# A change to a kernel

A Trainium2 kernel in raw Bass. Each change is traced through the code before it is run; then its result is given, and at the end why.

## The inputs

From the reference program:

~~~python
D_MODEL = 1024
BATCH = 1
SEQ = 512
DEPTH = 2
DEC_BATCH = 8
DEC_SEQ = 8
PAST_LEN = 1024
PAGE_SIZE = 128
N_EVEN = (DEPTH + 1) // 2
N_ODD = DEPTH // 2
ATT_HEADS = 8
HEAD_DIM = 64
ATT_WIDTH = ATT_HEADS * HEAD_DIM
MOBA_BLOCK = 256
MOBA_TOPK = 3
Q_BLOCK = 128
LRU_WIDTH = 512
LRU_BLOCKS = 8
LRU_BLOCK_DIM = LRU_WIDTH // LRU_BLOCKS
LRU_C = 8.0
CONV_W = 4
EVEN_IN = 3 * ATT_WIDTH + 2 * LRU_WIDTH
EVEN_MIX = ATT_WIDTH + LRU_WIDTH
SSD_INNER = 2 * D_MODEL
SSD_HEAD_DIM = 64
SSD_HEADS = SSD_INNER // SSD_HEAD_DIM
SSD_GROUPS = 8
SSD_HPG = SSD_HEADS // SSD_GROUPS
SSD_STATE = 128
SSD_CHUNK = 128
SSD_CONV_DIM = SSD_INNER + 2 * SSD_GROUPS * SSD_STATE
SSD_IN = SSD_INNER + SSD_CONV_DIM + SSD_HEADS
D_FF = 2816
N_EXPERTS = 8
TOP_K = 2
D_FF_EXPERT = 1408
DN_ALPHA = (2 * DEPTH) ** 0.25
DN_BETA = (8 * DEPTH) ** -0.25
LN_EPS = 1e-5
RMS_EPS = 1e-6
kernel_name = 'moba_rglru_ssd_hybrid_step'
F32 = jnp.float32
~~~

The reference program's inputs, by name, type and shape:

~~~text
x_prompt: float32 [1, 512, 1024]
x_sample: float32 [8, 8, 1024]
cache_k: float32 [1, 80, 128, 8, 64]
cache_v: float32 [1, 80, 128, 8, 64]
page_table: int32 [8, 8]
state_lru_h: float32 [1, 8, 512]
state_lru_conv: float32 [1, 8, 3, 512]
state_ssm: float32 [1, 8, 32, 64, 128]
state_ssd_conv: float32 [1, 8, 3, 4096]
w_in_even: float32 [1, 1024, 2560]
lru_conv_w: float32 [1, 4, 512]
lru_conv_b: float32 [1, 512]
lru_w_a: float32 [1, 8, 64, 64]
lru_b_a: float32 [1, 8, 64]
lru_w_x: float32 [1, 8, 64, 64]
lru_b_x: float32 [1, 8, 64]
lru_lambda: float32 [1, 8, 64]
w_out_even: float32 [1, 1024, 1024]
ssd_w_in: float32 [1, 1024, 6176]
ssd_conv_w: float32 [1, 4, 4096]
ssd_conv_b: float32 [1, 4096]
ssd_dt_bias: float32 [1, 32]
ssd_a_log: float32 [1, 32]
ssd_d: float32 [1, 32]
ssd_norm_g: float32 [1, 2048]
ssd_w_out: float32 [1, 2048, 1024]
ffn_w1: float32 [1, 1024, 2816]
ffn_w3: float32 [1, 1024, 2816]
ffn_w2: float32 [1, 2816, 1024]
moe_router: float32 [1, 1024, 8]
moe_w1: float32 [1, 8, 1024, 1408]
moe_w3: float32 [1, 8, 1024, 1408]
moe_w2: float32 [1, 8, 1408, 1024]
ln_mix_g: float32 [2, 1024]
ln_mix_b: float32 [2, 1024]
ln_ffn_g: float32 [2, 1024]
ln_ffn_b: float32 [2, 1024]
~~~

## The kernel

This version passes the check below. Parts that the changes do not touch are left out, as marked.

~~~python
from contextlib import ExitStack
import numpy as np
# ... lines 3 to 8 stand in the diff
AX = mybir.AxisListType.X
ds = bass.ds
P = 128
D = 1024
KD = D // P
SEQ, DEC_B, DEC_T = 512, 8, 8
NS = DEC_B * DEC_T
T = SEQ + NS
HALF = T // 2
NCH = SEQ // P
# ... lines 19 to 21 left out
HEADS, HD = 8, 64
# ... lines 23 to 30 left out
SG, SH, SN = 8, 32, 128
# ... lines 32 to 35 left out
NE, FE, FET = 8, 1408, 1408 // P
ALPHA = float(4 ** 0.25)
LN_EPS, RMS_EPS = 1e-5, 1e-6
NEG = -1e30
# ... lines 40 to 46 stand in the diff
C_L4 = C_L3 + FT
C_XBC = C_L4 + KD
C_DT = C_XBC + XBC // 2
C_Z = C_DT + 1
# ... lines 51 to 56 stand in the diff
    def __call__(self, ins):
        ins.then_inc(self.sem, 1)
        self.n += 1
        self.eng.wait_ge(self.sem, self.n + self.turn)
    def enter(self, i, per):
        self.per, self.n0, self.turn = per, self.n, i * per
    def leave(self, turns):
        assert self.n - self.n0 == self.per
        self.n, self.turn = self.n0 + turns * self.per, 0
def build(nc, I, O):
    ctx = ExitStack()
    with ctx:
        def sb(name, shape, dt=F32):
            return ctx.enter_context(nc.sbuf_tensor(name, shape, dt))
        def sem(name):
            return ctx.enter_context(nc.semaphore(name))
        ring = sb("ring", [P, SLOTS, KMAX, CW])
        xT = sb("xT", [P, KD, T])
# ... lines 75 to 80 left out
        ident = sb("ident", [P, P])
        ones = sb("ones", [P, P])
# ... lines 83 to 85 left out
        seq_maskT = sb("seq_maskT", [NS, NS])
        expand = sb("expand", [NS, 4, P])
        of_seq = sb("of_seq", [NS, DEC_B])
        run_row = sb("run_row", [SH, T])
        tri = sb("tri", [P, 8, 8])
        gate_w = sb("gate_w", [P, 2, LT, P])
        router = sb("router", [P, KD, NE])
        dt_par = sb("dt_par", [SH, 4])
# ... lines 94 to 101 stand in the diff
            assert off + n <= ARENA, (off, dims, ARENA)
            v = arena[:, off:off + n]
            if len(dims) == 2:
                return v.rearrange("p (a b) -> p a b", a=dims[0])
# ... lines 106 to 111 stand in the diff
        shist_in = at(21248, SCONV)
        par_in = at(25344, 3, P)
        h0_in = at(25728, 512)
# ... lines 115 to 155 left out
        d_exp = stat[:, 0:XT]
        st_out = at(31072, 2, P)
        z_s = at(18432, 2, T)
# ... lines 159 to 170 stand in the diff
        conv_w_s = par[:, 0, :].rearrange("p (w t) -> p w t", w=CONV_W)
        conv_b_s = par[:, 1, 0:32]
        norm_g = par[:, 1, 32:48]
        ln_g = [par[:, 1, 48:56], par[:, 1, 80:88], par[:, 1, 56:64], par[:, 1, 88:96]]
        ln_b = [par[:, 1, 64:72], par[:, 1, 96:104], par[:, 1, 72:80], par[:, 1, 104:112]]
        conv_w_l = par[:, 2, 0:16].rearrange("p (w t) -> p w t", w=CONV_W)
        conv_b_l = par[:, 2, 16:20]
# ... lines 178 to 203 stand in the diff
        sc_mm, mx_ok, ex_ok, pn_ok, pt_mm, pt_ok, o_mm, o_up = [sem(n) for n in ("sc_mm", "mx_ok", "ex_ok", "pn_ok", "pt_mm", "pt_ok", "o_mm", "o_up")]
# ... lines 205 to 213 stand in the diff
        ss_mm, ss_ok, ss_out = sem("ss_mm"), sem("ss_ok"), sem("ss_out")
# ... lines 215 to 221 stand in the diff
            return w[k0 * P:(k0 + nk) * P, :].rearrange("(k p) n -> p k n", p=P)[:, :, ds(c0, CW)]
        @block.sync
        def _(sp):
            for c in range(NCH):
                sp.dma_start(xin[:, c, :], I["x_prompt"][0, c * P:(c + 1) * P, :]).then_inc(in_x, 16)
            sp.dma_start(xin[0:NS, NCH, :], I["x_sample"].rearrange("b t d -> (b t) d")).then_inc(in_x, 16)
            def load(c, i, parts):
                slot = c % SLOTS
                sp.wait_ge(used, c + 1 + SLOTS * i)
                for dst, src in parts(ring[:, slot]):
                    sp.dma_start(dst, src).then_inc(loaded[slot], 16)
            def pair(w, k0, nk, c0):
                h = nk // 2
                return lambda s: [(s[:, 0:h, :], cols(w, k0, h, c0)), (s[:, h:nk, :], cols(w, k0 + h, nk - h, c0))]
            def up(w1, w3, c0):
                def tile(w):
                    return w.rearrange("(k p) n -> p k n", p=P)[:, :, ds(c0, P)]
                return lambda s: [(s[:, 0:KD, 0:P], tile(w1)), (s[:, 0:KD, P:CW], tile(w3))]
# ... lines 240 to 245 left out
            sp.wait_ge(in_pages, 16)
            sp.wait_ge(lru_end, 1)
            for pr in range(DEC_B // 2):
                for which, cache in ((0, I["cache_k"]), (1, I["cache_v"])):
                    for q in range(4):
                        if which == 1:
                            sp.wait_ge(kt_mm, 4 * (4 * pr + q + 1))
                        elif pr > 0:
                            sp.wait_ge(s_o, 2 * (pr - 1) + q // 2 + 1)
                        for pg in range(QUAD):
                            at_page = (2 * pr + q // 2) * NPAGES + (q % 2) * QUAD + pg
                            page = sp.value_load(pages[0:1, at_page:at_page + 1], min_val=0, max_val=NPOOL - 1)
                            sp.dma_start(kv[q][:, pg, :], cache[0][page].rearrange("t h d -> t (h d)")).then_inc(kv_in[q], 16)
# ... lines 259 to 261 left out
            w1, w3 = I["ffn_w1"][0], I["ffn_w3"][0]
# ... lines 263 to 272 left out
            with sp.Fori(0, XBC // 2 // SLOTS) as i:
                for j in range(SLOTS):
                    load(C_XBC + j, i, pair(w, 0, KD, (i * SLOTS + j) * CW + 2048))
# ... lines 276 to 278 left out
            with sp.Fori(0, XT // 2 // SLOTS) as i:
                for j in range(SLOTS):
                    load(C_Z + j, i, pair(w, 0, KD, (i * SLOTS + j) * CW))
            w = I["ssd_w_out"][0]
# ... lines 283 to 297 stand in the diff
                return ap.rearrange("o (t p) -> (o t) p", p=P)
            ld = pool.dma_start
            ld(par_in[:, 0, :], I["ssd_conv_w"][0].rearrange("w (t p) -> (w t) p", p=P)).then_inc(in_par, 16)
            for lo, name in ((0, "ssd_conv_b"), (32, "ssd_norm_g"), (48, "ln_mix_g"), (64, "ln_mix_b"),
                             (80, "ln_ffn_g"), (96, "ln_ffn_b")):
                src = rowsof(I[name], 0)
                ld(par_in[lo:lo + src.shape[0], 1, :], src).then_inc(in_par, 16)
# ... lines 305 to 316 left out
            pool.memset(ident[:], 0.0)
            pool.memset(ones[:], 1.0)
            pool.memset(qk_mask[:], 0.0)
            pool.memset(sl_mask[:], 0.0)
            pool.memset(seq_mask[:], 0.0)
            pool.memset(seq_maskT[:], 0.0)
            pool.memset(expand[:], 0.0)
# ... lines 324 to 329 stand in the diff
            for hh in range(2):
                for n, name in enumerate(("lru_w_a", "lru_w_x")):
                    src = I[name][0].rearrange("(t h) d e -> h d t e", h=2)[hh]
                    ld(gate_w[64 * hh:64 * hh + 64, n, :, 64 * hh:64 * hh + 64], src).then_inc(in_gatew, 16)
            sel = pool.affine_select
# ... lines 335 to 340 stand in the diff
            sel(out=smt, in_=smt, compare_op=ALU.is_ge, fill=NEG, base=0, pattern=[[-DEC_T, DEC_B], [-1, DEC_T]], channel_multiplier=1)
            sel(out=of_seq[:], in_=of_seq[:], compare_op=ALU.is_ge, fill=0.0, base=0, pattern=[[-DEC_T, DEC_B]], channel_multiplier=1)
            for pr in range(4):
                v = expand[:, pr, :].rearrange("p (b h q) -> p b h q", b=2, h=HEADS)
                sel(out=v, in_=v, compare_op=ALU.not_equal, fill=1.0, base=-2 * DEC_T * pr,
                    pattern=[[-DEC_T, 2], [0, HEADS], [-1, DEC_T]], channel_multiplier=1)
            for e in range(1, NE):
# ... lines 348 to 352 left out
            sel(out=of_seq[:], in_=of_seq[:], compare_op=ALU.is_ge, fill=0.0, base=DEC_T - 1, pattern=[[DEC_T, DEC_B]],
                channel_multiplier=-1).then_inc(const_ok, 1)
# ... lines 355 to 357 left out
            for t_, pn, sn in ((k_tok, "k_prompt", "k_sample"), (v_tok, "v_prompt", "v_sample")):
                dst = O[pn][0, 0].rearrange("(c p) h d -> p c (h d)", p=P)
                st(dst, t_[:, 0:NCH, :]).then_inc(kv_out, 16)
                st(O[sn][0].rearrange("b t h d -> (b t) (h d)"), t_[0:NS, NCH, :]).then_inc(kv_out, 16)
            for g in range(SG):
                for j in range(2):
# ... lines 364 to 366 left out
                    if t == 0:
                        pool.wait_ge(row_ok, 1)
# ... lines 369 to 374 left out
            st(O["ssd_conv_prompt"][0, 0], tail_s[0:HIST, :]).then_inc(tl_out, 16)
            st(O["ssd_conv_sample"][0].rearrange("b t d -> (b t) d"), tail_s[HIST:HIST + DEC_B * HIST, :]).then_inc(tl_out, 16)
            st(O["lru_h_prompt"][0], tail_l[0:1, :]).then_inc(tl_out, 16)
            st(O["lru_h_sample"][0], tail_l[1:9, :]).then_inc(tl_out, 16)
            st(O["lru_conv_prompt"][0, 0], tail_l[9:12, :]).then_inc(tl_out, 16)
            st(O["lru_conv_sample"][0].rearrange("b t d -> (b t) d"), tail_l[12:36, :]).then_inc(tl_out, 16)
# ... lines 381 to 389 left out
            pool.wait_ge(tl_out, 96)
# ... lines 391 to 393 left out
        CHUNKS = [(P, c * P) for c in range(NCH)] + [(NS, SEQ)]
        @block.tensor
        def _(pe):
            mmul, tr = pe.matmul, pe.transpose
            pe.sem_inc(used, SLOTS)
            def unit(stage, n, bank, parts, X, M=P):
                pe.wait_ge(free[stage], n + 1)
                if stage == "l1":
                    pe.wait_ge(free_act1, n + 1)
                total = sum(p[4] for p in parts)
                for s, v, _, _, _ in parts:
                    pe.wait_ge(s, v)
                tiles = 1 if M < P else 2
                for q, (_, _, slot, k0, nk) in enumerate(parts):
                    for j in range(tiles):
                        for k in range(nk):
                            for h in range(2):
                                last = mmul(ps[0:M, bank + 2 * j + h, 0:HALF], slot[:, k, j * P:j * P + M],
                                            X[:, k0 + k, HALF * h:HALF * (h + 1)],
                                            start=(k0 + k == 0), stop=(k0 + k == total - 1))
                    last.then_inc(used, 1)
# ... lines 415 to 570 left out
            for t in range(XT):
                for hh in range(2):
                    sel = ident[0:SH, 2 * t + hh:2 * t + hh + 1].broadcast_to([SH, 64])
# ... lines 574 to 576 left out
            for g in range(SG):
# ... lines 578 to 598 left out
                for j in range(2):
# ... lines 600 to 613 left out
                    for hh in range(2):
                        sel = ident[0:SH, 2 * t + hh:2 * t + hh + 1].broadcast_to([SH, 64])
# ... lines 616 to 618 left out
                    for hh in range(2):
# ... lines 620 to 623 left out
                        sel = ident[0:SH, h:h + 1].broadcast_to([SH, P])
# ... lines 625 to 664 left out
            for n in range(9):
                if n >= 2:
                    pe.wait_ge(tl_up, n - 1)
                for q in range(4):
                    t = 4 * n + q
                    if n < 8:
                        last = tr(ps[0:27, n % 2, q * P:(q + 1) * P], ssd_tail[:, t, :], ident[:])
                    else:
                        last = tr(ps[0:36, n % 2, q * P:(q + 1) * P], lru_tail[:, q, :], ident[:])
                last.then_inc(tl_mm, 1)
            pe.wait_ge(tl_up, 9)
            pe.wait_ge(in_router, 16)
            for c, (m, c0) in enumerate(CHUNKS):
# ... lines 678 to 706 stand in the diff
                    n = 2 * c + hf
                    if n >= 4:
                        pe.wait_ge(out_up, n - 3)
                    for k in range(4):
                        last = tr(ps[0:m, n % 4, k * P:(k + 1) * P], xT[:, 4 * hf + k, c0:c0 + m], ident[:])
                    last.then_inc(out_mm, 1)
        @block.scalar
        def _(act):
            f = act.activation
            link = Chain(act, act_c)
            def banks(b):
                return ps[:, b:b + 2, 0:HALF]
            def halves(v):
                return v.rearrange("p (h n) -> p h n", h=2)
            def layer_norm(n):
                for k in range(KD):
                    act.wait_ge(ln_c, KD * n + k + 1)
                    f(sq[:, k, :], xT[:, k, :], ACT.Square).then_inc(ln_sq, 1)
                act.wait_ge(ln_var, n + 1)
                f(halves(std), banks(2), ACT.Sqrt, bias=eps[:, 0:1], scale=1.0 / D).then_inc(ln_std, 1)
                for k in range(KD):
                    act.wait_ge(ln_n, KD * n + k + 1)
                    f(xT[:, k, :], xT[:, k, :], ACT.Identity, bias=ln_b[n][:, k:k + 1], scale=ln_g[n][:, k:k + 1]).then_inc(ln_out, 1)
            act.wait_ge(const_ok, 1)
            act.wait_ge(p_up, 1)
            act.sem_inc(free_act1, 2)
            def l1(n, j):
                act.wait_ge(used, done("l1", n))
                f(halves(proj[:, ds(2 * n + 1, 1), :].rearrange("p o n -> p (o n)")), banks(4 * (j % 2) + 2), ACT.Copy).then_inc(free_act1, 1)
# ... lines 736 to 741 left out
            f(stat[:, 8:12], stat[:, 4:8], ACT.Exp, scale=-1.0).then_inc(lam_e, 1)
            act.wait_ge(lam_u, 1)
            f(stat[:, 16:20], stat[:, 12:16], ACT.Ln).then_inc(lam_l, 1)
            for t in range(LT):
                act.wait_ge(gr_mm, t + 1)
                f(halves(lru_a[:, t * T:(t + 1) * T]), banks(2 * t), ACT.Sigmoid, bias=b_gate[0][:, t:t + 1]).then_inc(gr_ok, 1)
            for t in range(LT):
                act.wait_ge(gi_mm, t + 1)
                f(halves(lru_i[:, t * T:(t + 1) * T]), banks(2 * t), ACT.Sigmoid, bias=b_gate[1][:, t:t + 1]).then_inc(gi_ok, 1)
            act.wait_ge(la_ok, 1)
            link(f(lru_t[:], lru_a[:], ACT.Tanh, scale=-1.0))
            f(lru_a[:], lru_a[:], ACT.Exp).then_inc(a_ok, 1)
            f(proj[:, 16:20, :], proj[:, 16:20, :], ACT.Gelu_apprx_tanh).then_inc(g_ok, 1)
            act.wait_ge(a2_ok, 1)
            f(lru_t[:], lru_t[:], ACT.Sqrt).then_inc(s_ok, 1)
            act.wait_ge(lru_end, 1)
            for n in range(8):
                act.wait_ge(kvt_tr, n + 1)
                dst = (k_tok if n < 4 else v_tok)
                f(dst[0:NS, NCH, (n % 4) * P:(n % 4 + 1) * P], ps[0:NS, 2 * (n % 4) + 1, 0:P], ACT.Copy).then_inc(kvt_up_a, 1)
# ... lines 762 to 811 left out
            act.sem_inc(free["xb"], 2)
            act.sem_inc(cv_s, 1)
            def raw_out(n, j):
# ... lines 815 to 822 left out
                last.then_inc(free["xb"], 1)
            def conv_silu(n):
                act.wait_ge(cv_y, n + 3)
# ... lines 826 to 828 left out
                last.then_inc(cv_s, 1)
# ... lines 830 to 833 left out
            act.wait_ge(dt_a, 1)
            f(tmpr[0:SH, 2, :], tmpr[0:SH, 1, :], ACT.Exp, scale=-1.0)
            f(dt_par[:, 3:4], dt_par[:, 1:2], ACT.Exp).then_inc(dt_e, 1)
            act.wait_ge(dt_u, 1)
            f(tmpr[0:SH, 1, :], tmpr[0:SH, 3, :], ACT.Ln).then_inc(dt_l, 1)
            act.wait_ge(cs_ok, 1)
            f(rows[0:SH, ECR, :], rows[0:SH, CSR, :], ACT.Exp)
            f(tmpr[0:SH, 0, :], tmpr[0:SH, 0, :], ACT.Exp).then_inc(ec_ok, 1)
            for g in range(SG):
                act.wait_ge(g_mm, g + 1)
                f(b_tok[:, 0:NCH, :].rearrange("p c n -> p (c n)"), ps[:, 2, :], ACT.Copy).then_inc(g_up_a, 1)
                for j in range(2):
                    t = 2 * g + j
                    act.wait_ge(h0_tr, t + 1)
                    f(h0t[:].rearrange("p (u b) n -> p u (b n)", u=2), ps[:, 3:5, :], ACT.Copy).then_inc(h0_up, 1)
                    act.wait_ge(yi_mm, t + 1)
                    f(exs[:, 0:SEQ], ps[:, 6, :], ACT.Copy)
                    f(exs[:, SEQ:T], ps[:, 7, 0:NS], ACT.Copy).then_inc(ex_up, 1)
# ... lines 852 to 859 left out
            act.sem_inc(free["z"], 1)
            act.sem_inc(z_rt, 1)
            def z_unit(i, j):
                n = SLOTS * i + j
                act.wait_ge(used, done("z", n))
                act.wait_ge(z_gate, n + 1)
                f(z_s[:].rearrange("p k (h n) -> p (k h) n", h=2), ps[:, 0:4, 0:HALF], ACT.Silu).then_inc(free["z"], 1)
                act.wait_ge(z_gate, n + 2)
                f(z_q[:], xbc[:, ds(2 * n, 2), :], ACT.Square).then_inc(z_sqd, 1)
                act.wait_ge(z_sum, n + 1)
                act.wait_ge(z_ok, n + 1)
                f(halves(z_r), banks(4), ACT.Sqrt, bias=eps[:, 1:2], scale=1.0 / (2 * P)).then_inc(z_rt, 1)
            with act.Fori(0, XT // 2 // SLOTS) as i:
                for j in range(SLOTS):
                    z_unit(i, j)
# ... lines 875 to 886 stand in the diff
            link = Chain(dve, dve_c)
            tt, tsc, stt, cp = dve.tensor_tensor, dve.tensor_scalar, dve.scalar_tensor_tensor, dve.tensor_copy
            def banks(b):
                return ps[:, b:b + 2, 0:HALF]
            def halves(v):
                return v.rearrange("p (h n) -> p h n", h=2)
            def layer_norm(n):
# ... lines 894 to 896 left out
                for k in range(KD):
                    tt(xT[:, k, :], xT[:, k, :], std[:], ALU.subtract).then_inc(ln_c, 1)
                dve.wait_ge(ln_std, n + 1)
                link(dve.reciprocal(rstd[:], std[:]))
                for k in range(KD):
                    tt(xT[:, k, :], xT[:, k, :], rstd[:], ALU.mult).then_inc(ln_n, 1)
            def residual(stage, n, bank, last=None):
                dve.wait_ge(used, done(stage, n))
                for q in range(2):
                    i = stt(halves(xT[:, 2 * n + q, :]), halves(xT[:, 2 * n + q, :]), ALPHA, banks(bank + 2 * q), ALU.mult, ALU.add)
                i.then_inc(last or free[stage], 1)
            for k in range(KD):
# ... lines 909 to 911 left out
                cp(xT[:, k, SEQ:T], ps[:, b + 1, 0:NS]).then_inc(x_up, 1)
# ... lines 913 to 922 left out
            dve.sem_inc(free["l1"], 2)
            def l1(n, j):
                dve.wait_ge(used, done("l1", n))
                cp(halves(proj[:, ds(2 * n, 1), :].rearrange("p o n -> p (o n)")), banks(4 * (j % 2))).then_inc(free["l1"], 1)
# ... lines 927 to 932 left out
            dve.wait_ge(free["l1"], 12)
# ... lines 934 to 994 left out
            for n in range(8):
                dve.wait_ge(kvt_tr, n + 1)
                dst = (k_tok if n < 4 else v_tok)
# ... lines 998 to 1026 left out
            for pr in range(DEC_B // 2):
# ... lines 1028 to 1062 left out
                for hh in range(2):
                    r = 64 * hh
                    for b2 in range(2):
                        c0 = SEQ + DEC_T * (2 * pr + b2)
# ... lines 1067 to 1070 left out
            dve.sem_inc(free["l2"], 2)
# ... lines 1072 to 1075 left out
            dve.sem_inc(free["l3"], 2)
# ... lines 1077 to 1085 left out
            dve.sem_inc(free["l4"], 2)
# ... lines 1087 to 1155 left out
            for g in range(SG):
# ... lines 1157 to 1167 left out
                tt(b_seq[0:NS], ps[0:NS, 1, P:2 * P].unsqueeze(1).broadcast_to([NS, DEC_B, P]),
                   of_seq[:].unsqueeze(2).broadcast_to([NS, DEC_B, P]), ALU.mult).then_inc(g_up, 1)
# ... lines 1170 to 1176 left out
                dve.sem_inc(st_up, 1)
                for j in range(2):
# ... lines 1179 to 1190 left out
                    tt(xbc[:, t, P:T], xbc[:, t, P:T], t_buf[:, P:T], ALU.add).then_inc(y_ok, 1)
# ... lines 1192 to 1194 left out
                    tt(v, v, ps[:, 4:6, :], ALU.add).then_inc(ss_ok, 1)
# ... lines 1196 to 1198 left out
            dve.sem_inc(z_gate, 1)
            dve.sem_inc(z_ok, 1)
            def z_unit(i, j):
                n = SLOTS * i + j
                v = xbc[:, ds(2 * n, 2), :]
                dve.wait_ge(free["z"], n + 2)
# ... lines 1205 to 1217 left out
            dve.sem_inc(free["l6"], 2)
            for j in range(KD // 2):
                residual("l6", j, 4 * (j % 2), ln_ready if j == 3 else None)
# ... lines 1221 to 1223 left out
            for n in range(9):
                dve.wait_ge(tl_mm, n + 1)
                if n < 8:
# ... lines 1227 to 1235 stand in the diff
            cp(lg[:, 0:32], ps[:, 4, 0:32])
            link(cp(lg[0:NS, 32:40], ps[0:NS, 4, 32:40]))
            l3 = lg.rearrange("p (c e) -> p c e", c=5)
            gg = g_w[:, 10:90].rearrange("p (u n) -> p u n", u=2)
            gt = g_w[:, 100:140].rearrange("p (c e) -> p c e", c=5)
            rank = g_w[:, 140:180].rearrange("p (c e) -> p c e", c=5)
            sel = g_w[:, 180:220].rearrange("p (c e) -> p c e", c=5)
# ... lines 1243 to 1252 left out
            for r in range(2):
                link(tsc(sel, rank, float(r), None, ALU.is_equal))
                link(tt(sel, sel, l3, ALU.mult))
                link(dve.tensor_reduce(best[r], sel, AX, ALU.add))
            tt(g_w[:, 5:10], best[1], best[0], ALU.subtract).then_inc(rt_d, 1)
            dve.wait_ge(rt_e, 1)
            link(tsc(best[0], g_w[:, 0:5], 1.0, None, ALU.add))
# ... lines 1260 to 1298 stand in the diff
                m = CHUNKS[n // 2][0]
                cp(y_out[0:m, n // 2, 512 * (n % 2):512 * (n % 2) + 512], ps[0:m, n % 4, :]).then_inc(out_up, 1)
_INS = ["x_prompt", "x_sample", "cache_k", "cache_v", "page_table", "state_lru_h", "state_lru_conv", "state_ssm",
# ... lines 1302 to 1304 left out
_OUTS = [("y_prompt", (1, SEQ, D)), ("y_sample", (DEC_B, DEC_T, D)),
# ... lines 1306 to 1311 left out
def kernel(**inputs):
# ... lines 1313 to 1315 left out
    arrays, I, O = {}, {}, {}
    for name in _INS:
        a = np.ascontiguousarray(inputs[name])
        arrays["in_" + name] = a
        I[name] = nc.dram_tensor("in_" + name, a.shape, mybir.dt.from_np(a.dtype), kind="ExternalInput").ap()
    for name, shape in _OUTS:
        O[name] = nc.dram_tensor("out_" + name, shape, F32, kind="ExternalOutput").ap()
# ... lines 1323 to 1325 left out
~~~

## The check

Each version is built for the chip and then run in the instruction-level simulator with its race detector on. The run must end, and the outputs must be finite and agree with the reference within bounds. A version can fail by a data race, a semaphore race, a deadlock, NaN or inf, wrong values, a read of memory that it has not written, or a refusal by the build. The simulator fills memory that was never written with NaN and refuses most reads of bytes that still belong to an earlier tile.

## Change 1, to the kernel above

~~~diff
--- before.py
+++ after.py
@@ -3,6 +3,7 @@
 import concourse.bass as bass
 from concourse import mybir
 F32 = mybir.dt.float32
+F32R = mybir.dt.float32r
 I32 = mybir.dt.int32
 ALU = mybir.AluOpType
 ACT = mybir.ActivationFunctionType
@@ -40,7 +41,10 @@
 SLOTS = 4
 KMAX = 11
 CW = 2 * P
-MOE_SLOTS = 5
+RAW = 3
+CAP = 192
+RMAX = 13
+BIG = 4096.0
 C_L1 = 0
 C_L2 = C_L1 + 10
 C_L3 = C_L2 + KD // 2
@@ -51,6 +55,7 @@
 C_L6 = C_Z + XT // 2
 C_MOE = C_L6 + KD
 PER_E = FET + KD // 2
+TILES = 2 * PER_E
 class Chain:
     def __init__(self, eng, sem):
         self.eng, self.sem, self.n, self.turn = eng, sem, 0, 0
@@ -94,8 +99,13 @@
         eps = sb("eps", [P, 2])
         pages = sb("pages", [1, DEC_B * NPAGES], I32)
         stat = sb("stat", [P, 160])
+        before = sb("before", [P, P])
+        iota_i = sb("iota_i", [P, CAP], I32)
+        expert_of = sb("expert_of", [1, 16], I32)
+        n_rounds = sb("n_rounds", [1, 1], I32)
         ARENA = nc.sbuf_bytes_remaining // 4 - 16
         arena = sb("arena", [P, ARENA])
+        arena_base = nc.sbuf_base - 4 * ARENA
         ps = ctx.enter_context(nc.psum_tensor("ps", [P, 8, 512], F32))
         def at(off, *dims):
             n = int(np.prod(dims))
@@ -106,6 +116,8 @@
             if len(dims) == 3:
                 return v.rearrange("p (a b c) -> p a b c", a=dims[0], b=dims[1])
             return v
+        def split_at(name, off, *dims):
+            return nc.alloc_sbuf_tensor_at(name, [P, *dims], F32R, offset=arena_base + 4 * off)
         proj = at(0, 20, T)
         cat = at(11520, 8, T)
         xin = at(16128, 5, D)
@@ -159,12 +171,22 @@
         z_q = at(19584, 2, T)
         z_r = at(20736, T)
         z_i = at(21312, T)
-        e_hid = at(0, FET, T)
-        yacc = at(6336, KD, T)
-        gb = at(10944, NE, T)
-        slot4 = at(21312, KMAX, CW)
-        g_w = at(24128, 40 * 8 * 3)
-        gT = at(25088, T)
+        xt_h, xt_l = split_at("xt_h", 0, 5, D), split_at("xt_l", 5120, 5, D)
+        xg_h, xg_l = split_at("xg_h", 10240, KD, CAP), split_at("xg_l", 11776, KD, CAP)
+        h_h, h_l = split_at("h_h", 13312, FET, CAP), split_at("h_l", 15424, FET, CAP)
+        yt_h, yt_l = split_at("yt_h", 13312, 2, D), split_at("yt_l", 15360, 2, D)
+        w_h, w_l = split_at("w_h", 17536, RAW, KMAX, P), split_at("w_l", 21760, RAW, KMAX, P)
+        hot = split_at("hot", 25984, 5, CAP)
+        hotT = split_at("hotT", 26944, 2, T)
+        yg = at(28096, KD, CAP)
+        h_s = at(29632, 2, CAP)
+        h_m = at(30016, 2, CAP)
+        slot_of = at(30400, RMAX + 2, 5)
+        gate_of = at(30480, RMAX + 2, 5)
+        iota = at(30560, CAP)
+        gate_now = at(30760, 5)
+        slot_gate = at(30768, 2)
+        g_w = at(24128, 1856)
         tail_s = at(26000, SCONV)
         tail_l = at(30096, 512)
         y_out = at(0, 5, D)
@@ -178,26 +200,26 @@
         b_gate = [par[:, 2, 20:24], par[:, 2, 24:28]]
         lam = par[:, 2, 28:32]
         loaded = [sem(f"loaded{s}") for s in range(SLOTS)]
-        moe_loaded = [sem(f"moe_loaded{s}") for s in range(MOE_SLOTS)]
+        moe_loaded = [sem(f"moe_loaded{s}") for s in range(RAW)]
         used = sem("used")
         in_x, in_par, in_hist = sem("in_x"), sem("in_par"), sem("in_hist")
         in_gatew, in_small, in_router, in_pages = sem("in_gatew"), sem("in_small"), sem("in_router"), sem("in_pages")
         const_ok, pool_c, dve_c, act_c = sem("const_ok"), sem("pool_c"), sem("dve_c"), sem("act_c")
         x_tr, x_up = sem("x_tr"), sem("x_up")
         p_tr, p_up = sem("p_tr"), sem("p_up")
-        stages = ["l1", "l2", "l3", "l4", "xb", "dt", "z", "l6", "eu", "ed"]
+        stages = ["l1", "l2", "l3", "l4", "xb", "dt", "z", "l6"]
         first = dict(l1=C_L1, l2=C_L2, l3=C_L3, l4=C_L4, xb=C_XBC, dt=C_DT, z=C_Z, l6=C_L6)
         per_unit = dict(l4=2, l6=2)
         def done(stage, n):
             return SLOTS + first[stage] + per_unit.get(stage, 1) * (n + 1)
         free = {s: sem(f"free_{s}") for s in stages}
         free_act1 = sem("free_act1")
-        silu_ok = {s: sem(f"silu_{s}") for s in ("l3", "eu")}
+        silu_ok = {s: sem(f"silu_{s}") for s in ("l3",)}
         ln_ready = sem("ln_ready")
         ln_mu, ln_c, ln_sq, ln_var, ln_std, ln_n, ln_out = [sem(f"ln_{n}") for n in ("mu", "c", "sq", "var", "std", "n", "out")]
         uc_ok, gr_mm, gr_ok, gi_mm, gi_ok = [sem(n) for n in ("uc_ok", "gr_mm", "gr_ok", "gi_mm", "gi_ok")]
         lam_e, lam_u, lam_l = sem("lam_e"), sem("lam_u"), sem("lam_l")
-        la_ok, a_ok, a2_ok, s_ok, g_ok, rec_ok = [sem(n) for n in ("la_ok", "a_ok", "a2_ok", "s_ok", "g_ok", "rec_ok")]
+        la_ok, a_ok, a2_ok, s_ok, g_ok = [sem(n) for n in ("la_ok", "a_ok", "a2_ok", "s_ok", "g_ok")]
         lru_end = sem("lru_end")
         kvt_tr, kvt_up, kvt_up_a, kv_out = sem("kvt_tr"), sem("kvt_up"), sem("kvt_up_a"), sem("kv_out")
         qx_ok = sem("qx_ok")
@@ -205,9 +227,9 @@
         kv_in = [sem(f"kv_in{n}") for n in range(4)]
         kt_mm, kt_dve, kt_act, qs_mm = sem("kt_mm"), sem("kt_dve"), sem("kt_act"), sem("qs_mm")
         s_bias, s_ex, s_pn, s_ptm, s_ptu, s_o, s_ou = [sem(n) for n in ("s_bias", "s_ex", "s_pn", "s_ptm", "s_ptu", "s_o", "s_ou")]
-        cv_raw, cv_y, cv_s = sem("cv_raw"), sem("cv_y"), sem("cv_s")
-        ap_e, dt_a, dt_e, dt_u, dt_l, cs_ok, ec_ok, row_ok = [sem(n) for n in ("ap_e", "dt_a", "dt_e", "dt_u", "dt_l", "cs_ok", "ec_ok", "row_ok")]
-        dg_ok, tk_mm, tk_up = sem("dg_ok"), sem("tk_mm"), sem("tk_up")
+        cv_y, cv_s = sem("cv_y"), sem("cv_s")
+        dt_a, dt_e, dt_u, dt_l, cs_ok, ec_ok, row_ok = [sem(n) for n in ("dt_a", "dt_e", "dt_u", "dt_l", "cs_ok", "ec_ok", "row_ok")]
+        tk_mm, tk_up = sem("tk_mm"), sem("tk_up")
         g_mm, g_up, g_up_a, st_mm, st_up = [sem(n) for n in ("g_mm", "g_up", "g_up_a", "st_mm", "st_up")]
         h0_in_s, h0_tr, h0_up = sem("h0_in_s"), sem("h0_tr"), sem("h0_up")
         yi_mm, ex_up, cs_mm, e_ok, m_ok, yt_mm, y_ok = [sem(n) for n in ("yi_mm", "ex_up", "cs_mm", "e_ok", "m_ok", "yt_mm", "y_ok")]
@@ -215,7 +237,13 @@
         fs_mm, fs_up, fs_out = sem("fs_mm"), sem("fs_up"), sem("fs_out")
         z_gate, z_sqd, z_sum, z_rt, z_ok = [sem(n) for n in ("z_gate", "z_sqd", "z_sum", "z_rt", "z_ok")]
         tl_mm, tl_up, tl_out = sem("tl_mm"), sem("tl_up"), sem("tl_out")
-        rt_mm, rt_d, rt_e, rt_g, gt_mm, gt_up, gb_mm, gb_up = [sem(n) for n in ("rt_mm", "rt_d", "rt_e", "rt_g", "gt_mm", "gt_up", "gb_mm", "gb_up")]
+        rt_mm, rt_d, rt_e, rt_m, ct_mm, rt_ok = [sem(n) for n in ("rt_mm", "rt_d", "rt_e", "rt_m", "ct_mm", "rt_ok")]
+        xt_mm, xt_hi, xt_lo = sem("xt_mm"), sem("xt_hi"), sem("xt_lo")
+        w_hi, w_lo, w_used = sem("w_hi"), sem("w_lo"), sem("w_used")
+        hot_ok, ga_mm, ga_hi, ga_lo = sem("hot_ok"), sem("ga_mm"), sem("ga_hi"), sem("ga_lo")
+        e_silu, e_bank, e_h, d_ok = sem("e_silu"), sem("e_bank"), sem("e_h"), sem("d_ok")
+        ty_mm, ty_hi, ty_lo, sc_y, sc_ok = sem("ty_mm"), sem("ty_hi"), sem("ty_lo"), sem("sc_y"), sem("sc_ok")
+        th_mm, th_ok, sg_mm, sg_ok = sem("th_mm"), sem("th_ok"), sem("sg_mm"), sem("sg_ok")
         out_mm, out_up, out_st = sem("out_mm"), sem("out_up"), sem("out_st")
         block = ctx.enter_context(nc.Block())
         def cols(w, k0, nk, c0):
@@ -283,15 +311,26 @@
             for j in range(KD // 2):
                 for h in range(2):
                     load(C_L6 + 2 * j + h, 0, pair(w, 8 * h, 8, j * CW))
-            moe_slot = [slot4] + [ring[:, (C_MOE + m) % SLOTS] for m in range(SLOTS)]
-            with sp.Fori(0, NE) as e:
+            sp.wait_ge(used, SLOTS + C_MOE)
+            sp.sem_inc(w_lo, 2 * RAW)
+            sp.wait_ge(rt_ok, 1)
+            rounds = sp.value_load(n_rounds[0:1, 0:1], min_val=1, max_val=RMAX)
+            def moe_chunk(r, e, m):
+                sp.wait_ge(w_lo, 2 * (PER_E * r + m) + 2)
                 w1, w3, w2 = (I[n][0][e] for n in ("moe_w1", "moe_w3", "moe_w2"))
-                for m in range(PER_E):
-                    s = m % MOE_SLOTS
-                    sp.wait_ge(used, C_MOE + m + PER_E * e)
-                    parts = up(w1, w3, m * P) if m < FET else pair(w2, 0, FET, (m - FET) * CW)
-                    for dst, src in parts(moe_slot[s]):
-                        sp.dma_start(dst, src).then_inc(moe_loaded[s], 16)
+                parts = up(w1, w3, m * P) if m < FET else pair(w2, 0, FET, (m - FET) * CW)
+                for dst, src in reversed(parts(ring[:, m % RAW])):
+                    sp.dma_start(dst, src).then_inc(moe_loaded[m % RAW], 16)
+            e0 = sp.value_load(expert_of[0:1, 0:1], min_val=0, max_val=NE - 1)
+            for m in range(2):
+                moe_chunk(0, e0, m)
+            with sp.Fori(0, rounds) as r:
+                e = sp.value_load(expert_of[0:1, ds(r, 1)], min_val=0, max_val=NE - 1)
+                for m in range(2, PER_E):
+                    moe_chunk(r, e, m)
+                e = sp.value_load(expert_of[0:1, ds(r + 1, 1)], min_val=0, max_val=NE - 1)
+                for m in range(2):
+                    moe_chunk(r + 1, e, m)
         @block.gpsimd
         def _(pool):
             def rowsof(ap, n):
@@ -324,6 +363,8 @@
             pool.memset(of_seq[:], 1.0)
             pool.memset(run_row[:], 1.0)
             pool.memset(tri[:], 0.0)
+            pool.memset(before[:], 1.0)
+            pool.iota(iota_i[:], pattern=[[1, CAP]], base=0, channel_multiplier=0)
             pool.memset(eps[:, 0:1], LN_EPS)
             pool.memset(eps[:, 1:2], RMS_EPS)
             link(pool.memset(gate_w[:], 0.0))
@@ -335,6 +376,7 @@
             sel(out=ident[:], in_=ident[:], compare_op=ALU.not_equal, fill=1.0, base=0, pattern=[[-1, P]], channel_multiplier=1)
             sel(out=qk_mask[:], in_=qk_mask[:], compare_op=ALU.is_ge, fill=NEG, base=0, pattern=[[-1, P]], channel_multiplier=1)
             sel(out=sl_mask[:], in_=sl_mask[:], compare_op=ALU.is_ge, fill=NEG, base=0, pattern=[[1, P]], channel_multiplier=-1)
+            sel(out=before[:], in_=before[:], compare_op=ALU.is_ge, fill=0.0, base=-1, pattern=[[1, P]], channel_multiplier=-1)
             sm = seq_mask[:].rearrange("p (b t) -> p b t", t=DEC_T)
             smt = seq_maskT[:].rearrange("p (b t) -> p b t", t=DEC_T)
             sel(out=sm, in_=sm, compare_op=ALU.is_ge, fill=NEG, base=0, pattern=[[DEC_T, DEC_B], [1, DEC_T]], channel_multiplier=-1)
@@ -678,29 +720,97 @@
                 for k in range(KD):
                     last = mmul(ps[0:m, 4, c * NE:(c + 1) * NE], xT[:, k, c0:c0 + m], router[:, k, :], start=(k == 0), stop=(k == KD - 1))
             last.then_inc(rt_mm, 1)
-            pe.wait_ge(rt_g, 1)
-            for c, (m, c0) in enumerate(CHUNKS):
-                last = tr(ps[0:NE, 4 + c // 4, (c % 4) * P:(c % 4) * P + m], stat[0:m, c * NE:(c + 1) * NE], ident[0:m, 0:m])
-            last.then_inc(gt_mm, 1)
-            pe.wait_ge(gt_up, 1)
-            for e in range(NE):
-                if e >= 4:
-                    pe.wait_ge(gb_up, e - 3)
-                for h in range(2):
-                    last = mmul(ps[:, 2 * (e % 4) + h, 0:HALF], ident[0:NE, e:e + 1].broadcast_to([NE, P]), gT[0:NE, HALF * h:HALF * (h + 1)], start=True, stop=True)
-                last.then_inc(gb_mm, 1)
-            pe.wait_ge(gb_up, NE)
-            moe_slot = [slot4] + [ring[:, (C_MOE + m) % SLOTS] for m in range(SLOTS)]
-            with pe.Fori(0, NE) as e:
-                for m in range(PER_E):
-                    s = m % MOE_SLOTS
-                    up = m < FET
-                    n = m if up else m - FET
-                    if not up and n == 0:
-                        pe.wait_ge(free["eu"], FET * e + FET + 2)
-                    unit("eu" if up else "ed", (FET if up else KD // 2) * e + n, 4 * (m % 2),
-                         [(moe_loaded[s], 32 * (3 * e + m // MOE_SLOTS + 1), moe_slot[s], 0, KD if up else FET)], xT if up else e_hid)
-                pe.wait_ge(free["ed"], (KD // 2) * e + KD // 2 + 2)
+            for n in range(10):
+                m, c0 = CHUNKS[n // 2]
+                if n >= 4:
+                    pe.wait_ge(xt_lo, n - 3)
+                for k in range(4):
+                    last = tr(ps[0:m, n % 4, k * P:(k + 1) * P], xT[:, 4 * (n % 2) + k, c0:c0 + m], ident[:])
+                last.then_inc(xt_mm, 1)
+            pe.wait_ge(rt_m, 1)
+            M = g_w[:, 10:50]
+            mmul(ps[:, 5, 0:40], before[:], M, start=True, stop=False, skip_group_check=True)
+            for c in range(NCH):
+                mmul(ps[:, 5, (c + 1) * NE:40], ones[:], M[:, c * NE:(c + 1) * NE].unsqueeze(1).broadcast_to([P, NCH - c, NE]),
+                     start=False, stop=(c == NCH - 1), skip_group_check=True)
+            for c in range(5):
+                last = mmul(ps[:, 6, 0:NE], ones[:], M[:, c * NE:(c + 1) * NE], start=(c == 0), stop=(c == 4))
+            last.then_inc(ct_mm, 1)
+            def gather(r):
+                pe.wait_ge(hot_ok, r + 1)
+                for s in range(4):
+                    if s >= 2:
+                        pe.wait_ge(ga_hi, 4 * r + s - 1)
+                        pe.wait_ge(ga_lo, 4 * r + s - 1)
+                    for src, b in ((xt_h, 3), (xt_l, 4)):
+                        for q in range(2):
+                            k = 2 * s + q
+                            for c, (m, _) in enumerate(CHUNKS):
+                                last = mmul(ps[:, b + 2 * (s % 2), q * CAP:(q + 1) * CAP], src[0:m, c, k * P:(k + 1) * P], hot[0:m, c, :],
+                                            start=(c == 0), stop=(c == NCH))
+                    last.then_inc(ga_mm, 1)
+            def turn(r):
+                pe.wait_ge(sc_ok, KD * r + 1)
+                pe.wait_ge(ga_hi, 4 * r + 4)
+                pe.wait_ge(ga_lo, 4 * r + 4)
+                for u, (m, s0) in enumerate(((P, 0), (NS, P))):
+                    for c, (n, c0) in enumerate(CHUNKS):
+                        last = tr(ps[0:m, 3 + 2 * u + c // 4, (c % 4) * P:(c % 4) * P + n], hot[0:n, c, s0:s0 + m].bitcast(F32), ident[0:n, 0:n])
+                last.then_inc(th_mm, 1)
+                for u, (m, s0) in enumerate(((P, 0), (NS, P))):
+                    for c, (n, c0) in enumerate(CHUNKS):
+                        last = mmul(ps[0:m, 7, u:u + 1], hot[0:n, c, s0:s0 + m].bitcast(F32), gate_now[0:n, c:c + 1], start=(c == 0), stop=(c == NCH))
+                last.then_inc(sg_mm, 1)
+                pe.wait_ge(th_ok, r + 1)
+                pe.wait_ge(sg_ok, r + 1)
+            rounds = None
+            pe.wait_ge(rt_ok, 1)
+            rounds = pe.value_load(n_rounds[0:1, 0:1], min_val=1, max_val=RMAX)
+            gather(0)
+            turn(0)
+            with pe.Fori(0, rounds) as r:
+                for v in range(PER_E):
+                    up = v < FET
+                    if v < 3 or v == 14:
+                        pe.wait_ge(d_ok, 4 * r + (v + 2 if v < 3 else 5))
+                    else:
+                        pe.wait_ge(e_bank, FET * r + v - 2)
+                    if v == FET:
+                        gather(r + 1)
+                        pe.wait_ge(e_h, FET * r + FET)
+                    K, x_h, x_l = (KD, xg_h, xg_l) if up else (FET, h_h, h_l)
+                    if v == 0:
+                        pe.wait_ge(ga_hi, 4 * r + 4)
+                        pe.wait_ge(ga_lo, 4 * r + 4)
+                    for j in range(2):
+                        u = 2 * v + j
+                        pe.wait_ge(w_lo, 2 * RAW + 1 + u + TILES * r)
+                        o = ps[:, v % 3, j * CAP:(j + 1) * CAP]
+                        for n, (w, x) in enumerate(((w_h, x_h), (w_l, x_h), (w_h, x_l))):
+                            for k in range(K):
+                                last = mmul(o, w[:, u % RAW, k, :], x[:, k, :], start=(n == 0 and k == 0), stop=(n == 2 and k == K - 1))
+                        last.then_inc(w_used, 1)
+                pe.wait_ge(d_ok, 4 * r + 8)
+                pe.wait_ge(ga_hi, 4 * r + 8)
+                pe.wait_ge(ga_lo, 4 * r + 8)
+                for u, (m, s0) in enumerate(((P, 0), (NS, P))):
+                    for k in range(KD):
+                        last = tr(ps[0:m, 3 + 2 * u + k // 4, (k % 4) * P:(k % 4 + 1) * P], yg[:, k, s0:s0 + m], ident[:])
+                    last.then_inc(ty_mm, 1)
+                pe.wait_ge(ty_lo, 2 * r + 2)
+                for k in range(KD):
+                    if k >= 2:
+                        pe.wait_ge(sc_ok, KD * r + k)
+                    b = 3 + 2 * (k % 2)
+                    for h in range(2):
+                        cs_ = slice(HALF * h, HALF * (h + 1))
+                        n = 0
+                        for y in (yt_h, yt_l):
+                            for u, m in ((0, P), (1, NS)):
+                                last = mmul(ps[:, b + h, 0:HALF], y[0:m, u, k * P:(k + 1) * P], hotT[0:m, u, cs_], start=(n == 0), stop=(n == 3))
+                                n += 1
+                    last.then_inc(sc_y, 1)
+                turn(r + 1)
             layer_norm(3)
             for c, (m, c0) in enumerate(CHUNKS):
                 for hf in range(2):
@@ -875,12 +985,45 @@
             layer_norm(2)
             act.wait_ge(rt_d, 1)
             f(g_w[:, 0:5], g_w[:, 5:10], ACT.Exp).then_inc(rt_e, 1)
-            with act.Fori(0, NE) as e:
-                for m in range(FET):
-                    act.wait_ge(used, SLOTS + C_MOE + PER_E * e + m + 1)
-                    if m == 0:
-                        act.wait_ge(used, SLOTS + C_MOE + PER_E * e)
-                    f(halves(e_hid[:, m, :]), banks(4 * (m % 2)), ACT.Silu).then_inc(silu_ok["eu"], 1)
+            act.wait_ge(tl_out, 96)
+            for n in range(10):
+                m = CHUNKS[n // 2][0]
+                act.wait_ge(xt_mm, n + 1)
+                f(xt_h[0:m, n // 2, 512 * (n % 2):512 * (n % 2) + 512], ps[0:m, n % 4, :], ACT.Copy).then_inc(xt_hi, 1)
+            act.wait_ge(rt_ok, 1)
+            rounds = act.value_load(n_rounds[0:1, 0:1], min_val=1, max_val=RMAX)
+            def w_round(r, u):
+                m, j = u // 2, u % 2
+                K = KD if m < FET else FET
+                if j == 0 or u == 3:
+                    act.wait_ge(moe_loaded[m % RAW], 32 * (5 * r + m // RAW + 1))
+                act.wait_ge(w_used, TILES * r + u + 1)
+                f(w_h[:, u % RAW, 0:K, :], ring[:, m % RAW, 0:K, j * P:(j + 1) * P], ACT.Copy).then_inc(w_hi, 1)
+            def gather_lo(r):
+                for s in range(4):
+                    act.wait_ge(ga_mm, 4 * r + s + 1)
+                    f(xg_l[:, 2 * s:2 * s + 2, :].rearrange("p k n -> p (k n)"), ps[:, 4 + 2 * (s % 2), 0:2 * CAP], ACT.Copy).then_inc(ga_lo, 1)
+            act.sem_inc(w_used, RAW)
+            act.sem_inc(d_ok, 4)
+            for u in range(RAW):
+                w_round(0, u)
+            gather_lo(0)
+            with act.Fori(0, rounds) as r:
+                for v in range(PER_E):
+                    for u in (2 * v + 3, 2 * v + 4):
+                        w_round(r + u // TILES, u % TILES)
+                    act.wait_ge(w_used, RAW + 2 * v + 2 + TILES * r)
+                    if v < FET:
+                        act.wait_ge(e_bank, FET * r + v + 1)
+                        f(h_s[:, v % 2, :], ps[:, v % 3, 0:CAP], ACT.Silu).then_inc(e_silu, 1)
+                    else:
+                        w = 2 * (v - FET)
+                        f(yg[:, w:w + 2, :].rearrange("p k n -> p (k n)"), ps[:, v % 3, 0:2 * CAP], ACT.Copy).then_inc(d_ok, 1)
+                    if v == FET - 1:
+                        gather_lo(r + 1)
+                for u, m in ((0, P), (1, NS)):
+                    act.wait_ge(ty_mm, 2 * r + u + 1)
+                    f(yt_h[0:m, u, :].rearrange("p (g n) -> p g n", g=2), ps[0:m, 3 + 2 * u:5 + 2 * u, :], ACT.Copy, scale=slot_gate[0:m, u:u + 1]).then_inc(ty_hi, 1)
             layer_norm(3)
         @block.vector
         def _(dve):
@@ -1227,9 +1370,7 @@
                     cp(tail_s[0:27, n * 512:(n + 1) * 512], ps[0:27, n % 2, :]).then_inc(tl_up, 1)
                 else:
                     cp(tail_l[0:36, :], ps[0:36, n % 2, :]).then_inc(tl_up, 1)
-            for k in range(KD):
-                dve.wait_ge(ln_out, 2 * KD + k + 1)
-                tsc(yacc[:, k, :], xT[:, k, :], ALPHA, None, ALU.mult)
+            dve.wait_ge(tl_out, 96)
             lg, gts = stat[:, 40:80], stat[:, 0:40]
             link(dve.memset(lg, 0.0))
             dve.wait_ge(rt_mm, 1)
@@ -1260,39 +1401,118 @@
             link(dve.reciprocal(best[0], best[0]))
             link(tt(best[1], best[0], g_w[:, 0:5], ALU.mult))
             G = gts.rearrange("p (c e) -> p c e", c=5)
+            Mf = g_w[:, 10:50]
+            M = Mf.rearrange("p (c e) -> p c e", c=5)
+            link(tsc(Mf, g_w[:, 140:180], 1.5, None, ALU.is_lt))
+            dve.memset(Mf[NS:P, 32:40], 0.0).then_inc(rt_m, 1)
             for r in range(2):
                 link(tsc(sel, rank, float(r), None, ALU.is_equal))
                 link(tt(sel, sel, best[r].unsqueeze(2).broadcast_to([P, 5, NE]), ALU.mult))
                 if r == 0:
                     link(cp(G, sel))
-            tt(G, G, sel, ALU.add).then_inc(rt_g, 1)
-            dve.wait_ge(gt_mm, 1)
-            cp(gT[0:NE, 0:SEQ], ps[0:NE, 4, :])
-            cp(gT[0:NE, SEQ:T], ps[0:NE, 5, 0:NS]).then_inc(gt_up, 1)
-            for e in range(NE):
-                dve.wait_ge(gb_mm, e + 1)
-                cp(halves(gb[:, e, :]), banks(2 * (e % 4))).then_inc(gb_up, 1)
-            dve.wait_ge(gb_up, NE)
-            dve.sem_inc(free["eu"], 2)
-            dve.sem_inc(free["ed"], 2)
-            with dve.Fori(0, NE) as e:
-                link.enter(e, FET)
-                for m in range(FET):
-                    dve.wait_ge(silu_ok["eu"], FET * e + m + 1)
-                    v = halves(e_hid[:, m, :])
-                    link(tt(v, v, banks(4 * (m % 2) + 2), ALU.mult))
-                    tt(e_hid[:, m, :], e_hid[:, m, :], gb[:, ds(e, 1), :].rearrange("p o n -> p (o n)"), ALU.mult).then_inc(free["eu"], 1)
-                for m in range(KD // 2):
-                    dve.wait_ge(used, SLOTS + C_MOE + PER_E * e + FET + m + 1)
-                    b = 4 * ((FET + m) % 2)
-                    for q in range(2):
-                        last = tt(halves(yacc[:, 2 * m + q, :]), halves(yacc[:, 2 * m + q, :]), banks(b + 2 * q), ALU.add)
-                    last.then_inc(free["ed"], 1)
-            link.leave(NE)
-            dve.wait_ge(free["ed"], NE * (KD // 2) + 2)
+            link(tt(G, G, sel, ALU.add))
+            link(cp(iota, iota_i[:]))
+            for n in range(10):
+                m = CHUNKS[n // 2][0]
+                dve.wait_ge(xt_hi, n + 1)
+                c = slice(512 * (n % 2), 512 * (n % 2) + 512)
+                tt(xt_l[0:m, n // 2, c], ps[0:m, n % 4, :], xt_h[0:m, n // 2, c].bitcast(F32), ALU.subtract).then_inc(xt_lo, 1)
+            dve.wait_ge(xt_mm, 10)
             for k in range(KD):
-                last = cp(xT[:, k, :], yacc[:, k, :])
-            last.then_inc(ln_ready, 1)
+                last = tsc(xT[:, k, :], xT[:, k, :], ALPHA, None, ALU.mult)
+            link(last)
+            dve.wait_ge(ct_mm, 1)
+            Q, cnt, nr, incl, excl = g_w[:, 60:100], g_w[:, 230:238], g_w[:, 238:246], g_w[:, 246:254], g_w[:, 254:262]
+            tmp8 = g_w[:, 262:270]
+            link(stt(Q, ps[:, 5, 0:40], BIG, Mf, ALU.add, ALU.mult))
+            link(cp(cnt, ps[:, 6, 0:NE]))
+            link(tsc(nr, cnt, 0.5, None, ALU.is_gt))
+            for m in (1, 2):
+                link(tsc(tmp8, cnt, CAP * m + 0.5, None, ALU.is_gt))
+                link(tt(nr, nr, tmp8, ALU.add))
+            link(dve.tensor_tensor_scan(incl, ones[:, 0:NE], nr, 0.0, ALU.mult, ALU.add))
+            link(tt(excl, incl, nr, ALU.subtract))
+            NR = RMAX + 2
+            rounds3 = [P, NR, NE]
+            inr = g_w[:, 270:270 + NR * NE].rearrange("p (r e) -> p r e", e=NE)
+            off = g_w[:, 400:400 + NR * NE].rearrange("p (r e) -> p r e", e=NE)
+            sub = g_w[:, 530:530 + NR]
+            big = g_w[:, 600:600 + NR * 5 * NE].rearrange("p (r c e) -> p r c e", c=5, e=NE)
+            r_of = iota[:, 0:NR].unsqueeze(2).broadcast_to(rounds3)
+            link(tt(off, r_of, excl.unsqueeze(1).broadcast_to(rounds3), ALU.subtract))
+            link(tt(inr, r_of, incl.unsqueeze(1).broadcast_to(rounds3), ALU.is_lt))
+            link(stt(inr, off, 0.0, inr, ALU.is_ge, ALU.mult))
+            off2 = g_w[:, 1210:1210 + NR * NE].rearrange("p (r e) -> p r e", e=NE)
+            link(tt(off2, inr, iota[:, 0:NE].unsqueeze(1).broadcast_to(rounds3), ALU.mult))
+            link(dve.tensor_reduce(g_w[:, 550:550 + NR], off2, AX, ALU.add))
+            link(cp(expert_of[0:1, 0:NR], g_w[0:1, 550:550 + NR]))
+            link(cp(n_rounds[:], incl[0:1, NE - 1:NE]))
+            link(tt(off, off, inr, ALU.mult))
+            link(dve.tensor_reduce(sub, off, AX, ALU.add))
+            link(tsc(sub, sub, float(CAP), BIG, ALU.mult, ALU.add))
+            rounds4 = [P, NR, 5, NE]
+            for src, dst in ((Q, slot_of), (gts, gate_of)):
+                link(tt(big, src.rearrange("p (c e) -> p c e", c=5).unsqueeze(1).broadcast_to(rounds4), inr.unsqueeze(2).broadcast_to(rounds4), ALU.mult))
+                link(dve.tensor_reduce(dst[:], big, AX, ALU.add))
+            link(tt(slot_of[:], slot_of[:], sub.unsqueeze(2).broadcast_to([P, NR, 5]), ALU.subtract))
+            dve.sem_inc(rt_ok, 1)
+            rounds = dve.value_load(n_rounds[0:1, 0:1], min_val=1, max_val=RMAX)
+            def w_rest(r, u):
+                m, j = u // 2, u % 2
+                K = KD if m < FET else FET
+                dve.wait_ge(w_hi, TILES * r + u + 1)
+                tt(w_l[:, u % RAW, 0:K, :], ring[:, m % RAW, 0:K, j * P:(j + 1) * P], w_h[:, u % RAW, 0:K, :].bitcast(F32), ALU.subtract).then_inc(w_lo, 1)
+            def one_hot(r):
+                i = cp(gate_now, gate_of[:, ds(r, 1), :].rearrange("p o c -> p (o c)"))
+                for c in range(5):
+                    i = tsc(hot[:, c, :], iota, slot_of[:, ds(r, 1), c:c + 1].rearrange("p o c -> p (o c)"), None, ALU.is_equal)
+                i.then_inc(hot_ok, 1)
+            def gather_hi(r):
+                for s in range(4):
+                    dve.wait_ge(ga_mm, 4 * r + s + 1)
+                    cp(xg_h[:, 2 * s:2 * s + 2, :].rearrange("p k n -> p (k n)"), ps[:, 3 + 2 * (s % 2), 0:2 * CAP]).then_inc(ga_hi, 1)
+            def turned(r):
+                dve.wait_ge(th_mm, r + 1)
+                for u, m in ((0, P), (1, NS)):
+                    cp(hotT[0:m, u, 0:SEQ], ps[0:m, 3 + 2 * u, :])
+                    i = cp(hotT[0:m, u, SEQ:T], ps[0:m, 4 + 2 * u, 0:NS])
+                i.then_inc(th_ok, 1)
+                dve.wait_ge(sg_mm, r + 1)
+                cp(slot_gate[:, 0:1], ps[:, 7, 0:1])
+                cp(slot_gate[0:NS, 1:2], ps[0:NS, 7, 1:2]).then_inc(sg_ok, 1)
+            dve.sem_inc(e_bank, 2)
+            dve.sem_inc(sc_ok, 1)
+            one_hot(0)
+            for u in range(RAW):
+                w_rest(0, u)
+            gather_hi(0)
+            turned(0)
+            with dve.Fori(0, rounds) as r:
+                link.enter(r, FET)
+                for v in range(PER_E):
+                    for u in (2 * v + 3, 2 * v + 4):
+                        w_rest(r + u // TILES, u % TILES)
+                    if v < FET:
+                        dve.wait_ge(e_silu, FET * r + v + 1)
+                        hm = h_m[:, v % 2, :]
+                        i = tt(hm, h_s[:, v % 2, :], ps[:, v % 3, CAP:2 * CAP], ALU.mult)
+                        i.then_inc(e_bank, 1)
+                        dve.wait_ge(e_bank, 2 + FET * r + v + 1)
+                        link(cp(h_h[:, v, :], hm))
+                        tt(h_l[:, v, :], hm, h_h[:, v, :].bitcast(F32), ALU.subtract).then_inc(e_h, 1)
+                    if v == FET - 3:
+                        one_hot(r + 1)
+                    if v == FET - 1:
+                        gather_hi(r + 1)
+                for u, m in ((0, P), (1, NS)):
+                    dve.wait_ge(ty_hi, 2 * r + u + 1)
+                    stt(yt_l[0:m, u, :].rearrange("p (g n) -> p g n", g=2), ps[0:m, 3 + 2 * u:5 + 2 * u, :], slot_gate[0:m, u:u + 1],
+                        yt_h[0:m, u, :].bitcast(F32).rearrange("p (g n) -> p g n", g=2), ALU.mult, ALU.subtract).then_inc(ty_lo, 1)
+                for k in range(KD):
+                    dve.wait_ge(sc_y, KD * r + k + 1)
+                    tt(halves(xT[:, k, :]), halves(xT[:, k, :]), banks(3 + 2 * (k % 2)), ALU.add).then_inc(sc_ok, 1)
+                turned(r + 1)
+            dve.sem_inc(ln_ready, 1)
             layer_norm(3)
             for n in range(10):
                 dve.wait_ge(out_mm, n + 1)
~~~

### Trace

1. Hunks in order.
- Constants: `RAW = 3`, `CAP = 192`, `RMAX = 13`, `TILES = 30`; `MOE_SLOTS` goes.
- New tensors `before`, `iota_i`, `expert_of`, `n_rounds`; `arena_base` and F32R views through `split_at`.
- Arena map: `e_hid`, `yacc`, `gb`, `slot4`, `gT` are replaced by `xt_*`, `xg_*`, `h_*`, `yt_*`, `w_*`, `hot`, `hotT`, `yg` and small tables; `g_w` grows.
- Semaphores: `eu`/`ed` are dropped, about 25 are added.
- SP: weight chunks go to ring slots `m % RAW`, with the expert read at run time.
- Pool: `before` and `iota_i`.
- PE: token transposes, prefix counts, gather, up/down matmuls, scatter (banks 0-7).
- ACT: high halves, Silu, `yg`, `yt_h`.
- DVE: round tables, low halves, one-hot, accumulation into `xT`. `link.enter(e, FET)` becomes `link.enter(r, FET)`; `link.leave(NE)` is deleted.

2. Arena words. `xt_h` 0-5120, `xt_l` to 10240, `xg` to 13312, `h_h`/`h_l` to 15424/17536, `w_h` to 21760, `w_l` to 25984, `hot` to 26944, `hotT` to 28096, `yg` to 29632, tables to 30770. That stays under `st_out`'s end at 31328. The new `sb` tensors shrink ARENA by roughly 340 words; the total cannot be formed from the printed lines. `g_w` (24128-25984) lies under `w_l`: PE reads `M` before `ct_mm`, DVE waits for it, and `w_l` is first written after `rt_ok`. `tail_s` (26000-30096) lies under `hot` and `yg`: ACT and DVE both `wait_ge(tl_out, 96)`. `yt_*` lies on `h_*`: ACT writes `yt_h` after `ty_mm` and DVE writes `yt_l` after `ty_hi`, both behind the down matmuls on PE, and DVE rewrites `h_*` only after the scatter's `sc_y`. No overlap stays unordered.

3. Routing. `before[k,m]` is 1 for k < m. Bank 5 then gets each earlier chunk's totals over (4-c)*8 columns, equal to `40-(c+1)*8`. Rows 64-127 of chunk 4 are masked by `memset(Mf[NS:P, 32:40])`. 1152 assignments over eight experts give at most 6+7 = 13 rounds, equal to `RMAX`; thresholds 0.5, 192.5 and 384.5 cover 576 tokens. Unselected tokens get a slot near -4096, which matches no iota. Index r+1 is at most 13, inside the 15 written entries of `expert_of`. Values agree.

4. Weight ring. SP waits `2 * (PER_E * r + m) + 2` on `w_lo`, which starts at 6. For global chunk g that asks for 2g-4 DVE increments, so chunk g-3 is finished. 15 is a multiple of 3, so slots carry across rounds. `moe_loaded` asks for 32*(5r + m//3 + 1), matching two DMAs per chunk with one chunk in flight per slot. At v=14 ACT takes u=31 and 32, the next round's tiles 1 and 2, from chunks 0 and 1, which SP has prefetched. ACT's `w_used` target asks for PE tile u-3. Closed.

5. Does PE overwrite banks 0-2 early? At r=0, v=3 it waits `e_bank >= 1`, while DVE preloads 2, so this wait proves nothing about v=0. PE also waits `w_lo >= 13`, meaning `w_rest` u=6. DVE issues u=6 in its v=1 turn, after `wait_ge(e_bank, 2 + FET * r + v + 1)` for v=0. The bank is therefore read. Middle trip v=9: u=18 is done in DVE turn 7, after turn 6, whose bank is the one reused. v=14 waits `d_ok` 4r+5, ACT's copy of v=11. v=0 of the next round waits 4(r+1)+2 = 4r+6, the copy of v=12. The `w_lo` wait and the `d_ok` waits close it.

6. Banks 3-6. Gather groups are sequential within a bank, so `start` on the second leaves the first's data in place, as the Trainium skill's PSUM page says only bits are cleared. `ga_hi`/`ga_lo` at 4r+s-1 free each pair. ACT reads banks 4 and 6 while DVE reads 3 and 5. Scatter k >= 2 waits `sc_ok` 8r+k with a preload of 1, so k-2 is added. For `ty`, DVE follows ACT on the same banks through `ty_hi`. `turn(r+1)` waits 8(r+1)+1. Closed.

7. Cycle at v=11? PE's `gather(r+1)` needs `hot_ok`, given in DVE turn 8, and `ga_hi`, given in turn 10. DVE turn 10 needs w tiles 23 and 24, for which ACT needs PE tiles 20 and 21, both of v=10. PE has finished those. No cycle inside the loop.

8. Chain state. `enter` stores `self.turn = i * per`, and `__call__` waits on `self.n + self.turn`. Let n0 be the count at entry. Inside the loop one `link(cp(h_h[:, v, :], hm))` per up tile gives 11 = `FET` links a round. At round r the v-th link (v from 0) waits n0+v+1+11r, which is right.

After the loop the text runs `turned(r + 1)`, `dve.sem_inc(ln_ready, 1)`, `layer_norm(3)`. Is there a `link.leave`? The removed line is `-            link.leave(NE)`, and no added line calls it. So at `layer_norm(3)` the chain still has n = n0+11 and `turn = r * 11`, with `r` the variable of a finished loop.

9. `layer_norm` on DVE contains `link(dve.reciprocal(rstd[:], std[:]))`. At the first `link` of `layer_norm(3)` the Python n becomes n0+12, and the wait is for n0+12+11r. The increments that truly exist by then are 11*rounds from the loop plus 1 for that link: n0+11*rounds+1. With an incremented loop register left at `rounds`, the wait asks for n0+12+11*rounds, eleven more than will ever arrive. With rounds = 8, that is n0+100 against n0+89. Nothing later on DVE can run, `ln_n` never moves, and ACT, PE and the output stores stall behind it.

10. Could that wait still be met? If the value left after the loop were rounds-1, it would ask for n0+12+11*rounds-11 = n0+11*rounds+1, exactly what arrives. The printed lines do not show what `Fori` leaves in its variable; a counted loop normally exits with the bound. The builder might also refuse a use outside the loop. The omitted `leave` exists to remove this dependence: it sets n to n0+turns*per and `turn` to 0.

11. Weighing. Arena, weight ring, banks and token tables close. The only open fault is the chain never leaving the loop, met at the first `link` of the last layer norm on every schedule. The most likely form is a DVE wait that is never satisfied, so the run stops before the outputs are stored. A refusal of the stale variable, or a register that happens to hold the last trip, are the lesser alternatives.

Verdict before the run: it deadlocks (chance of passing: 22 in 100).

### Result

The version passed the check.

## Why change 1 passed

A near version failed with a data race:

~~~text
PsumBankConflict: PSUM bank conflict (core 0): PE WRITE(ps) and the earlier DVE READ(ps) both use PSUM bank 3, partitions 0-31, and nothing orders them: the earlier instruction is DVE instruction #1142 and engine PE is only synchronized with DVE instructions through #1141.
Prior Instruction I-12352 : DVE TensorCopy wait:S[ga_mm]>=3 out=[dt.float32r@xg_h_51_set+768:[[1536, 128], [1, 384]]] in=[dt.float32@ps_set+1536:[[4096, 128], [1, 384]]]  update:S[ga_hi]++1
[cut]
~~~

From that version to this one:

~~~diff
--- before.py
+++ after.py
@@ -752,4 +752,6 @@
             def turn(r):
                 pe.wait_ge(sc_ok, KD * r + 1)
+                pe.wait_ge(ga_hi, 4 * r + 4)
+                pe.wait_ge(ga_lo, 4 * r + 4)
                 for u, (m, s0) in enumerate(((P, 0), (NS, P))):
                     for c, (n, c0) in enumerate(CHUNKS):
@@ -790,4 +792,6 @@
                         last.then_inc(w_used, 1)
                 pe.wait_ge(d_ok, 4 * r + 8)
+                pe.wait_ge(ga_hi, 4 * r + 8)
+                pe.wait_ge(ga_lo, 4 * r + 8)
                 for u, (m, s0) in enumerate(((P, 0), (NS, P))):
                     for k in range(KD):
~~~

The easiest place to break is the hand-over of PSUM bank 3 from `gather(0)` to `turn(0)`. In `gather`, s=2 and s=3 wait only for `ga_hi` 1 and 2, so on leaving it PE has not waited for DVE's copies of s=2 (bank 3) and s=3 (bank 5). `turn(0)` then transposes into `3 + 2 * u + c // 4`, starting at bank 3. Its wait `sc_ok, KD * r + 1` asks for 1, which `dve.sem_inc(sc_ok, 1)` gives before `gather_hi(0)`.

The near version's message fits. The copy waiting for `ga_mm` >= 3 is s=2; 1536 = 3·512 is bank 3; `xg_h` +768 = 4·192 is k=4. PE is synchronized one DVE instruction short of it. The message does not name the PE write; it is likely `turn(0)`'s first transpose. Here `pe.wait_ge(ga_hi, 4 * r + 4)` asks for all four copies, and the `ga_lo` twin covers ACT's reads. The rule is the PSUM page's: two engines on one bank and quadrant must be ordered.

The chain left without `leave` also holds. `layer_norm(3)`'s first link waits for n0+12+11r, and n0+11·rounds+1 increments arrive by then. These are equal at r = rounds-1, so the variable likely keeps its last trip's value after the loop; no printed line shows it.

On a chip. No chip run of this version is shown, and a pass in the simulator leaves that open.

The trace in hindsight. Steps 8, 9 and 11 went wrong. Step 8 has `turned(r + 1)` run after the loop, but the diff indents it inside `with dve.Fori(0, rounds) as r:`; of the three, only `dve.sem_inc(ln_ready, 1)` and `layer_norm(3)` follow the loop. Step 9 took "an incremented loop register left at `rounds`", and step 10 supported it with "a counted loop normally exits with the bound", which no printed line states. Step 10 had already found that rounds-1 makes the wait exact, yet step 11 had the fault met "on every schedule" and put that case among "the lesser alternatives". The printed `Chain.__call__` shows only that the wait depends on the variable; the exact match in step 10 should have counted for as much as the overshoot. The passing version does lack `link.leave`, and the run ended.

Step 6 closed banks 3-6 too early. It quoted the waits inside `gather` but never listed what they leave unawaited, and for `turn` it named only the `sc_ok` count. Its `ga_hi, 4 * r + 4` wait, on which the reuse of bank 3 by `turn(0)` rests, was never visited.

To carry over. When one phase hands PSUM banks to another, count which readers' increments the producer has already awaited; waits inside a two-deep rotation that ask only for the reads of two turns back leave those of its last two turns open. A chain wait built from a loop variable and used after the loop should be computed for both possible final values, without calling a hang certain.
